# A change to a kernel

A Trainium2 kernel in Tile. Each change is traced through the code before it is run; then its result is given, and at the end why.

## The inputs

From the reference program:

~~~python
D_MODEL = 1024
BATCH = 1
SEQ = 512
DEPTH = 1
N_META = 16
EPS = 1e-6
DA_HEADS = 4
DA_HEAD_DIM = 64
DA_V_DIM = 2 * DA_HEAD_DIM
DA_WIDTH = DA_HEADS * DA_V_DIM
ROPE_THETA = 500000.0
ROPE_DIM = DA_HEAD_DIM // 4
Q_BLOCK = 128
GLA_HEADS = 4
GLA_DK = 64
GLA_DV = 128
GLA_WIDTH = GLA_HEADS * GLA_DV
GLA_GATE_RANK = 16
GLA_TAU = 16.0
GLA_CHUNK = 64
MIX_WIDTH = DA_WIDTH + GLA_WIDTH
IN_SIZES = (DA_HEADS * 2 * DA_HEAD_DIM, DA_HEADS * 2 * DA_HEAD_DIM, DA_WIDTH, GLA_HEADS * GLA_DK, GLA_HEADS * GLA_DK, GLA_WIDTH, GLA_WIDTH, GLA_GATE_RANK, GLA_GATE_RANK)
IN_WIDTH = sum(IN_SIZES)
PEER_HEADS = 8
PEER_NKEYS = 128
PEER_EXPERTS = PEER_NKEYS * PEER_NKEYS
PEER_KEY_DIM = 128
PEER_TOPK = 16
PEER_BLOCK = 256
kernel_name = 'hymba_diffattn_gla_peer_encoder'
_drawn_inputs = setup_inputs
def setup_inputs(seed: int = 0) -> dict:
    key = jax.random.key(seed)
    ks = jax.random.split(key, 24)
    nrm = lambda k, shape, s: jax.random.normal(k, shape, jnp.float32) * s
    gain = lambda k, shape: 1.0 + 0.02 * jax.random.normal(k, shape, jnp.float32)
    return {
        'x': nrm(ks[0], (BATCH, SEQ, D_MODEL), 1.0),
        'meta_tokens': nrm(ks[1], (N_META, D_MODEL), 1.0),
        'ln1_w': gain(ks[2], (DEPTH, D_MODEL)),
        'w_in': nrm(ks[3], (DEPTH, D_MODEL, IN_WIDTH), D_MODEL ** -0.5),
        'da_lambda_q1': nrm(ks[4], (DEPTH, DA_HEAD_DIM), 0.1),
        'da_lambda_k1': nrm(ks[5], (DEPTH, DA_HEAD_DIM), 0.1),
        'da_lambda_q2': nrm(ks[6], (DEPTH, DA_HEAD_DIM), 0.1),
        'da_lambda_k2': nrm(ks[7], (DEPTH, DA_HEAD_DIM), 0.1),
        'da_subln_w': gain(ks[8], (DEPTH, DA_V_DIM)),
        'gla_gate_w2_f': nrm(ks[9], (DEPTH, GLA_GATE_RANK, GLA_HEADS * GLA_DK), GLA_GATE_RANK ** -0.5),
        'gla_gate_b_f': nrm(ks[10], (DEPTH, GLA_HEADS * GLA_DK), 0.1),
        'gla_gate_w2_b': nrm(ks[11], (DEPTH, GLA_GATE_RANK, GLA_HEADS * GLA_DK), GLA_GATE_RANK ** -0.5),
        'gla_gate_b_b': nrm(ks[12], (DEPTH, GLA_HEADS * GLA_DK), 0.1),
        'gla_norm_w': gain(ks[13], (DEPTH, GLA_DV)),
        'w_out': nrm(ks[14], (DEPTH, MIX_WIDTH, D_MODEL), MIX_WIDTH ** -0.5),
        'ln2_w': gain(ks[15], (DEPTH, D_MODEL)),
        'peer_w_q': nrm(ks[16], (DEPTH, D_MODEL, PEER_HEADS * 2 * PEER_KEY_DIM), D_MODEL ** -0.5),
        'peer_sub_keys': nrm(ks[17], (DEPTH, PEER_HEADS, 2, PEER_NKEYS, PEER_KEY_DIM), PEER_KEY_DIM ** -0.5),
        'peer_u': nrm(ks[18], (DEPTH, PEER_EXPERTS, D_MODEL), D_MODEL ** -0.5),
        'peer_v': nrm(ks[19], (DEPTH, PEER_EXPERTS, D_MODEL), PEER_HEADS ** -0.5),
        'final_norm_w': gain(ks[20], (D_MODEL,)),
    }
def setup_inputs(seed=0):
    import zlib
    import numpy as np
    out = dict(_drawn_inputs(seed))
    spreads = {}
    factors = {'da_subln_w': 31.382,
     'gla_gate_b_f': 2.972,
     'gla_gate_b_b': 3.164,
     'gla_norm_w': 44.652,
     'final_norm_w': 25.839,
     'ln2_w': 18.465}
    for name, (base, spread) in spreads.items():
        noise = np.random.default_rng([zlib.crc32(name.encode()), seed]).standard_normal(out[name].shape)
        drawn = base * np.exp(spread * noise) if base else spread * noise
        out[name] = jnp.asarray(drawn.astype(out[name].dtype))
    for name, factor in factors.items():
        out[name] = (out[name] * factor).astype(out[name].dtype)
    return out
~~~

## The kernel

This version passes the check below. Parts that the changes do not touch are left out, as marked.

~~~python
import math
from contextlib import ExitStack
import numpy as np
import concourse.bass as bass
import concourse.tile as tile
from concourse import mybir
F32 = mybir.dt.float32
F32R = mybir.dt.float32r
F16 = mybir.dt.float16
BF = mybir.dt.bfloat16
I32 = mybir.dt.int32
I16 = mybir.dt.int16
U32 = mybir.dt.uint32
AF = mybir.ActivationFunctionType
ALU = mybir.AluOpType
AX = mybir.AxisListType
SYNC = mybir.DependencyInfo(mybir.DependencyClass.Sync, mybir.DependencyReason.DATA)
PSUM = bass.MemoryType.PSUM
DRAM = bass.MemoryType.DRAM
P = 128
D = 1024
KD = D // P
T = 512
NT = T // P
NM = 16
TM = T + NM
EPS = 1e-6
H = 4
LAM0 = 0.2
PH = 8
NK = 128
TOPK = 16
NE = NK * NK
LEVELS = [64, 32, 16, 8, 4, 2, 1]
ND = T - P
GS = 2.0 ** 14
SB = 3
AHEAD = 2
LAG = 3
GP = 0
C1 = 3.0
WB = 3
WL = 1
SC = 4
TK = 1, 1, 1, 1
TG = 6
TQ = 4
GA = 4
NSTG = 2
ET = 4
RI = 100
VS = 4
VR = 5
VG = 6
RA = 0.4
RV = 0.5
RUV = 2.6
LA = 40
NCAND = 80
G1 = 11
W0 = 2
TCA = {'schedule_with_timeline_sim': True}
WS = 3
ATAG = 'apa'
BL = 32
OB = 8
TE = 4
DN = 3
DM = 4
PF = 3, 13, 2
PG = 33, 49, 1
PU = 100
def _emit(ctx, tc, I, out, dbg=None, stop=None):
    nc = tc.nc
    dbg = dbg or {}
    def dump(name, src):
        if name in dbg:
            nc.sync.dma_start(out=dbg[name], in_=src)
    cst = ctx.enter_context(tc.tile_pool(name="cst", bufs=1))
    stm = ctx.enter_context(tc.tile_pool(name="stm", bufs=3))
    big = ctx.enter_context(tc.tile_pool(name="big", bufs=1))
    drm = ctx.enter_context(tc.tile_pool(name="drm", bufs=1, space=DRAM))
    psum = {}
    def bank(shape=(P, 512), tag="a"):
        pool, bufs = psum[tag]
        return pool.tile(list(shape), F32, name="bank" + tag, tag="bank" + tag, bufs=bufs)
    def load_c(name, shape, dt=F32):
        t_ = cst.tile(list(shape), dt, name=name)
        nc.sync.dma_start(out=t_, in_=I[name])
        return t_
    def load_b(name, n):
        t_ = cst.tile([P, n], F32, name=name)
        nc.sync.dma_start(out=t_, in_=I[name].to_broadcast([P, n]))
        return t_
    def fetch(src):
        raw = stm.tile([P, 1024], F32, name="raw", tag="raw", bufs=3)
        nc.sync.dma_start(out=raw, in_=src)
        return raw
    def stream(src, bufs=SB, eng=None, raw=None):
        raw = fetch(src) if raw is None else raw
        hi = stm.tile([P, 1024], F32R, name="hi", tag="hi", bufs=bufs)
        nc.scalar.copy(hi, raw)
        lo = stm.tile([P, 1024], F32R, name="lo", tag="lo", bufs=bufs)
        (eng or nc.vector).tensor_sub(lo, raw, hi.bitcast(F32))
        return hi, lo
    plan, ready = [], []
    def nxt():
        while plan and len(ready) < AHEAD + 1:
            ready.append(stream(*plan.pop(0)))
        return ready.pop(0)
    def mm3(o, ah, al, bh, bl, start, stop):
        nc.tensor.matmul(o, lhsT=ah, rhs=bh, start=start, stop=False)
        nc.tensor.matmul(o, lhsT=ah, rhs=bl, start=False, stop=False)
        return nc.tensor.matmul(o, lhsT=al, rhs=bh, start=False, stop=stop)
    def split(hi, lo, src, eng=None):
        nc.scalar.copy(hi, src)
        (eng or nc.vector).tensor_sub(lo, src, hi.bitcast(F32))
    def rstd(dst, ss, n):
        nc.scalar.activation(dst, ss, AF.Ln, scale=1.0 / n, bias=eps[:dst.shape[0]])
        nc.scalar.activation(dst, dst, AF.Exp, scale=-0.5)
        nc.vector.tensor_scalar(ss, ss, 1.0 / n, EPS, op0=ALU.mult, op1=ALU.add)
        nc.vector.tensor_mul(ss, ss, dst)
        nc.vector.scalar_tensor_tensor(ss, ss, -0.5, dst, op0=ALU.mult, op1=ALU.mult)
        nc.vector.scalar_tensor_tensor(dst, ss, 1.5, dst, op0=ALU.add, op1=ALU.mult)
    nc.scalar.preload_act_table_set("natural_log_exp_and_others")
    ident = cst.tile([P, P], F32, name="ident")
    eps = cst.tile([P, 1], F32, name="eps")
    nc.vector.memset(eps, EPS)
    hn0 = cst.tile([P, D], F32, name="hn0")
    acc0 = cst.tile([P, D], F32, name="acc0")
    idx = cst.tile([P, NK], I32, name="idx")
    sact = cst.tile([P, NK], F32, name="sact")
    ln2 = cst.tile([P, KD], F32, name="ln2")
    io16 = cst.tile([P, TOPK], F32, name="io16")
    act_hi = big.tile([P, KD, TM], F32R, name="act_hi", tag="act_hi")
    act_lo = big.tile([P, KD, TM], F32R, name="act_lo", tag="act_lo")
    hT_d = drm.tile([P, KD, ND], F32, name="hT_d")
    W_d = drm.tile([P, ND // BL, NK, BL], F32, name="W_d")
    A_d = drm.tile([P, NK, ND], F32, name="A_d")
    front = ExitStack()
    psf = ctx.enter_context(tc.tile_pool(name="psf", bufs=1, space=PSUM))
    psum.update(a=(psf, 4), g=(psf, 2), p=(psf, 2))
    f1 = front.enter_context(tc.tile_pool(name="f1", bufs=1))
    f2 = front.enter_context(tc.tile_pool(name="f2", bufs=2))
    def te(name, shape, dt=F32):
        return f2.tile(list(shape), dt, name=name, tag="te", bufs=TE)
    def tg(name, shape, dt=F32):
        return f2.tile(list(shape), dt, name=name, tag="tg", bufs=TG)
    def tq(name, shape, dt=F32):
        return f2.tile(list(shape), dt, name=name, tag="tq", bufs=TQ)
    def fx(name, shape, tag, dt=F32):
        return f1.tile(list(shape), dt, name=name, tag=tag)
    def top16(a, ai, sc):
        nc.vector.max(a[:, 0:8], sc)
        nc.vector.max_index(ai[:, 0:8], a[:, 0:8], sc)
        nc.vector.match_replace(sc, a[:, 0:8], sc, -3.0e38)
        nc.vector.max(a[:, 8:16], sc)
        nc.vector.max_index(ai[:, 8:16], a[:, 8:16], sc)
    def topk2(q, sm, cand, tf, eq, zs):
        ts_ = tsv[:, q].rearrange("p t h c r -> p (t h) c r")
        ti_ = tiv[:, q].rearrange("p t h c r -> p (t h) c r")
# ... lines 162 to 176 left out
        nc.vector.tensor_reduce(zs, gate, axis=AX.X, op=ALU.add)
        nc.vector.reciprocal(zs, zs)
        def th(v):
            return v.rearrange("p (t h) r -> p t h r", h=2)
        def dst(j):
            return sel[:, j, :, 2 * q:2 * q + 2, :]
        nc.vector.tensor_mul(dst(0), th(gate), th(zs[:, :, None].to_broadcast([P, PH, TOPK])))
# ... lines 184 to 209 left out
    GB = 32
    def gather(src, hk):
        r = gat[0]()
        g = nc.gpsimd.indirect_dma_start(out=r, out_offset=None, in_=src,
                                         in_offset=bass.IndirectOffsetOnAxis(ap=idx[:, hk:hk + 1], axis=0))
        if len(anchors) > 2:
            tc.add_manual_dep(g.ins, anchors[-3], SYNC, reason="pace")
        return r
    pend = []
    lag = [LAG]
    def use():
        half, hk, r = pend.pop(0)
        if half:
            nc.vector.scalar_tensor_tensor(acc0, r, sact[:, hk:hk + 1], acc0, op0=ALU.mult, op1=ALU.add)
            return
        nc.vector.tensor_tensor_reduce(r, r, hn0, scale=1.0, scalar=0.0, op0=ALU.mult, op1=ALU.add,
                                       accum_out=sact[:, hk:hk + 1])
        if hk % GB == GB - 1:
            w = slice(hk + 1 - GB, hk + 1)
            nc.scalar.activation(sact[:, w], sact[:, w], AF.Gelu)
            nc.vector.tensor_mul(sact[:, w], sact[:, w], gate0.rearrange("p h r -> p (h r)")[:, w])
    def flush():
        while pend:
            use()
    def sparse():
        for half in range(2):
            for hk in range(NK):
                if len(pend) > lag[0]:
                    use()
                pend.append((half, hk, gather(I["uv"[half]], hk)))
                yield
        flush()
    plan += [(I["win_n"][c],) for c in (4, 5)] + [(I["win_z"],)] + [(I["win_t"][c],) for c in range(8, 12)]
    plan += [(I["win_n"][c],) for c in (8, 9, 0, 1, 2, 3)] + [(I["win_t"][c],) for c in range(8)]
    plan += [(I["win_n"][c],) for c in (6, 7, 10, 11)]
    plan += [(I["wo"][c],) for c in range(8)]
    plan += [(I["wq"][c],) for c in range(16)]
    plan[:] = [(p_[0], SB, nc.gpsimd if PF[0] <= i < PF[1] and i % PF[2] == 0 or PG[0] <= i < PG[1] and i % PG[2] == 0 else None) for i, p_ in enumerate(plan)]
    ln1 = f1.tile([P, KD], F32, name="ln1")
    xT = [te("xT", [P, 2, TM]) for _ in range(KD // 2)]
    first = []
    nc.sync.dma_start(out=xT[0], in_=I["xT"][:, 0:2, :])
    nc.sync.dma_start(out=ln1, in_=I["ln1"])
    for c in range(1, KD // 2):
        if c < 3:
            first.append(fetch(plan[c - 1][0]))
        nc.sync.dma_start(out=xT[c], in_=I["xT"][:, 2 * c:2 * c + 2, :])
    xin = [fx("xa", [P, 2, D], "mixa"), fx("xb", [P, 2, D], "mixb"), fx("xm", [P, D], "grs")]
    for c in range(2):
        nc.sync.dma_start(out=xin[c], in_=I["x"][2 * c * P:2 * c * P + 2 * P, :].rearrange("(t p) d -> p t d", p=P))
    nc.sync.dma_start(out=xin[2][:NM], in_=I["meta"])
    nc.sync.dma_start(out=ident, in_=I["ident"])
    rsn = f1.tile([P, NT + 1], F32, name="rsn")
    nrs = f1.tile([P, NT + 1], F32, name="nrs")
    rsb = f1.tile([P, TM], F32, name="rsb")
    ss = f1.tile([P, NT + 1], F32, name="ss")
    nc.vector.memset(ss, 1.0)
    for k in range(KD):
        xk = xT[k // 2][:, k % 2, :]
        nc.scalar.activation(act_hi[:, k, :], xk, AF.Copy, scale=ln1[:, k:k + 1])
        nc.vector.scalar_tensor_tensor(act_lo[:, k, :], xk, ln1[:, k:k + 1], act_hi[:, k, :].bitcast(F32),
                                       op0=ALU.mult, op1=ALU.subtract)
        if k % 4 == 0:
            ready.append(stream(*plan.pop(0), raw=first[k // 4]))
    for t in range(NT + 1):
        r = P if t < NT else NM
# ... lines 276 to 279 left out
    def row_scale():
# ... lines 281 to 283 left out
        dm = f2.tile([NM, NM], F32, name="dm")
# ... lines 285 to 289 left out
        nc.tensor.matmul(b[:, :NM], lhsT=ones[:NM, :P], rhs=dm, start=True, stop=True)
        nc.scalar.copy(rsb[:, T:], b[:, :NM])
        nc.gpsimd.tensor_mul(ropc, ropc, rsb)
        nc.gpsimd.tensor_mul(rops, rops, rsb)
    nc.sync.dma_start(out=ln2, in_=I["ln2"])
    nc.sync.dma_start(out=io16, in_=I["iota"][:, :TOPK].to_broadcast([P, TOPK]))
    ropc = fx("ropc", [P, TM], "ropc")
    nc.sync.dma_start(out=ropc, in_=I["ropc"])
    rops = fx("rops", [P, TM], "rops")
    nc.sync.dma_start(out=rops, in_=I["rops"])
    rot = f1.tile([P, P], F32, name="rot")
    nc.sync.dma_start(out=rot, in_=I["rot"])
    def gemm_t(m, meta):
        hi, lo = nxt()
        hi = hi.rearrange("p (k m) -> p k m", m=P)
        lo = lo.rearrange("p (k m) -> p k m", m=P)
        res = []
        for w in ((slice(0, TM // 2), slice(TM // 2, TM)) if meta else (slice(0, T),)):
            b = bank(tag="g")[:m, :w.stop - w.start]
            for k in range(KD):
                mm3(b, hi[:, k, :m], lo[:, k, :m], act_hi[:, k, w], act_lo[:, k, w], k == 0, k == KD - 1)
            res.append((w, b))
        return res
    def proj_rope(c, meta, name):
        n = TM if meta else T
        raw = tq("rraw", [P, TM])
        dst = f1.tile([P, n], F32, name=name)
        for w, b in gemm_t(P, meta):
            nc.scalar.copy(raw[:, w], b)
            br = bank(tag="p")[:, :w.stop - w.start]
            nc.tensor.matmul(br, lhsT=rot, rhs=raw[:, w], start=True, stop=True)
            nc.vector.tensor_mul(dst[:, w], br, rops[:, w])
        nc.gpsimd.tensor_mul(raw[:, :n], raw[:, :n], ropc[:, :n])
        nc.vector.tensor_add(dst, dst, raw[:, :n])
        return dst
    def proj_half(c0, n, evac):
        parts = [nxt() for c in range(2)]
        for t in range(n):
            r = P if t < NT else NM
            cols = slice(t * P, t * P + r)
            b = bank(tag="g")
            for k in range(KD):
                hi, lo = parts[k // 4]
                w = slice((k % 4) * 256, (k % 4) * 256 + 256)
                mm3(b[:r, :256], act_hi[:, k, cols], act_lo[:, k, cols], hi[:, w], lo[:, w], k == 0, k == KD - 1)
            evac(t, r, b[:r, :256])
    lam4 = fx("lam4", [P, 4, 64], "S0")
    nc.sync.dma_start(out=lam4.rearrange("p a b -> p (a b)"), in_=I["lam"].to_broadcast([P, 256]))
    lsum = f1.tile([P, 2], F32, name="lsum")
# ... lines 339 to 343 left out
    nlam = f1.tile([P, 1], F32, name="nlam")
    nc.vector.tensor_sub(nlam, lsum[:, 1:2], lsum[:, 0:1])
    nc.vector.tensor_scalar(nlam, nlam, -LAM0, None, op0=ALU.add)
    subw = f1.tile([P, P], F32, name="subw")
    nc.sync.dma_start(out=subw, in_=I["subln"].to_broadcast([P, P]))
    nc.vector.tensor_scalar(subw, subw, 1.0 - LAM0, None, op0=ALU.mult)
    glan = f1.tile([P, P], F32, name="glan")
    nc.sync.dma_start(out=glan, in_=I["glan"].to_broadcast([P, P]))
    mixa = fx("mixa", [P, 4, T], "mixa")
    mixb = fx("mixb", [P, 4, T], "mixb")
    def attn_meta():
        smeta = f1.tile([P, 2, NT, H, NM], F32, name="smeta")
        mxm = f1.tile([P, 2, NT, H], F32, name="mxm")
        for c in range(2):
            rows = slice(64 * c, 64 * c + 64)
            b = bank(tag="p")
            for h in range(H):
                nc.tensor.matmul(b[2 * NM * h:2 * NM * (h + 1)], lhsT=kT[h][rows, T - NM:], rhs=qT[h][rows, :],
                                 start=True, stop=True)
            sT = tq("sT", [P, T])
            nc.scalar.copy(sT, b)
            b = bank((P, NT, H, 2 * NM), tag="p")
            for qt in range(NT):
                nc.tensor.transpose(out=b[:, qt].rearrange("p h m -> p (h m)"), in_=sT[:, qt * P:(qt + 1) * P],
                                    identity=ident)
            nc.scalar.copy(smeta[:, c], b[:, :, :, NM:])
        nc.vector.tensor_reduce(mxm, smeta, axis=AX.X, op=ALU.max)
        return smeta, mxm
    def attn_unit(qt, h, da, tag="a"):
        qc = slice(qt * P, (qt + 1) * P)
        s = [bank(tag=tag), bank(tag=tag)]
        sm = smeta[:, :, qt, h, :]
        for c in range(2):
            rows = slice(64 * c, 64 * c + 64)
            nc.tensor.matmul(s[c], lhsT=qT[h][rows, qc], rhs=kT[h][rows, :T], start=True, stop=True)
        mx = f2.tile([P, 2], F32, name="mx", bufs=4)
        for c in range(2):
            nc.vector.tensor_reduce(mx[:, c:c + 1], s[c], axis=AX.X, op=ALU.max)
        nb = f2.tile([P, 2], F32, name="nb", bufs=4)
        nc.vector.tensor_max(nb, mx, mxm[:, :, qt, h])
        nc.vector.tensor_scalar(nb, nb, -0.125, None, op0=ALU.mult)
        pr = te("pr", [P, 2, TM])
        z = f2.tile([P, 4], F32, name="zz", bufs=4)
        for c in range(2):
            nc.scalar.activation(pr[:, c, :T], s[c], AF.Exp, bias=nb[:, c:c + 1], scale=0.125,
                                 accum_out=z[:, c:c + 1])
            nc.scalar.activation(pr[:, c, T:], sm[:, c, :], AF.Exp, bias=nb[:, c:c + 1], scale=0.125,
                                 accum_out=z[:, 2 + c:3 + c])
        zt = f2.tile([P, 2], F32, name="zt", bufs=4)
        nc.vector.tensor_add(zt, z[:, 0:2], z[:, 2:4])
        rz = f2.tile([P, 2], F32, name="rz", bufs=4)
        nc.vector.reciprocal(rz, zt)
        sf = f2.tile([P, 1], F32, name="sf", bufs=4)
        nc.vector.scalar_tensor_tensor(sf, zt[:, 0:1], nlam, rz[:, 1:2], op0=ALU.mult, op1=ALU.mult)
        nc.vector.scalar_tensor_tensor(pr[:, 0, :], pr[:, 1, :], sf, pr[:, 0, :], op0=ALU.mult, op1=ALU.add)
        bt = s[0].rearrange("p (t n) -> p t n", n=P)
        btm = s[1][:, :P]
        bo = s[1][:, P:2 * P]
        for t in range(NT):
            nc.tensor.transpose(out=bt[:, t, :], in_=pr[:, 0, t * P:(t + 1) * P], identity=ident)
        nc.tensor.transpose(out=btm[:NM, :P], in_=pr[:, 0, T:], identity=ident)
        aT = tq("aT", [P, 4, P])
        aTm = f2.tile([NM, P], F32, name="aTm", bufs=3)
        nc.scalar.copy(aT, bt)
        nc.vector.tensor_copy(aTm, btm[:NM, :P])
        for t in range(NT + 1):
            nc.tensor.matmul(bo, lhsT=aT[:, t, :] if t < NT else aTm, rhs=vN[t][:P if t < NT else NM, h * P:(h + 1) * P],
                             start=(t == 0), stop=(t == NT))
        nc.scalar.activation(da[:, h, :], bo, AF.Copy, scale=rz[:, 0:1])
    def attn_fin(qt, da):
        ss = f2.tile([P, H], F32, name="ss4a")
        y = tq("dy", [P, H, P])
        for h in range(H):
            nc.vector.tensor_tensor_reduce(y[:, h, :], da[:, h, :], da[:, h, :], scale=1.0, scalar=0.0,
                                           op0=ALU.mult, op1=ALU.add, accum_out=ss[:, h:h + 1])
        rs = f2.tile([P, H], F32, name="rs4a")
        rstd(rs, ss, P)
        for h in range(H):
            nc.vector.scalar_tensor_tensor(y[:, h, :], da[:, h, :], rs[:, h:h + 1], subw, op0=ALU.mult, op1=ALU.mult)
        dump(f"da{qt}", y)
        b = bank((P, H, P), tag="g")
        for h in range(H):
            nc.tensor.transpose(out=b[:, h, :], in_=y[:, h, :], identity=ident)
        nc.scalar.copy(mixa[:, :, qt * P:(qt + 1) * P], b)
    w2 = tg("w2", [32, 512])
    nc.sync.dma_start(out=w2, in_=I["w2"])
    gb = f1.tile([P, 4], F32, name="gb")
    nc.sync.dma_start(out=gb, in_=I["gb"])
    msk = f1.tile([P, len(LEVELS), P], I16, name="msk")
    nc.sync.dma_start(out=msk, in_=I["msk"])
    ones = f1.tile([P, P + 1], F32, name="ones")
# ... lines 435 to 437 left out
        def ev(t, r, b):
            nc.scalar.activation(gv[:r, t, :], b, AF.Copy, scale=rsn[:r, t:t + 1])
# ... lines 440 to 457 left out
    zT = tg("zT", [32, TM])
    for w, b in gemm_t(32, True):
        nc.vector.tensor_mul(zT[:, w], b, rsb[:32, w])
    def proj_g(c, meta, scale, name):
        o = f1.tile([P, TM if meta else T], F32, name=name)
        for w, b in gemm_t(P, meta):
            nc.vector.scalar_tensor_tensor(o[:, w], b, scale, rsb[:, w], op0=ALU.mult, op1=ALU.mult)
        return o
    gk = [proj_g(8 + c, True, 1.0, f"gk{c}") for c in range(2)]
    gq = [proj_g(10 + c, False, 0.125, f"gq{c}") for c in range(2)]
    def proj_gr(pair):
        gr = fx(f"gr{pair}", [P, NT, 256], "grs")
        def ev(t, r, b):
            e = tq("sil", [P, 2, 256])
            nc.scalar.activation(e[:, 0], b, AF.Exp, scale=nrs[:, t:t + 1])
            nc.scalar.activation(e[:, 1], b, AF.Copy, scale=rsn[:, t:t + 1])
            nc.vector.tensor_scalar(e[:, 0], e[:, 0], 1.0, None, op0=ALU.add)
            nc.vector.reciprocal(e[:, 0], e[:, 0])
            nc.vector.tensor_mul(e[:, 1], e[:, 0], e[:, 1])
            nc.gpsimd.tensor_mul(gr[:, t, :].rearrange("p (h v) -> p h v", h=2),
                                 e[:, 1].rearrange("p (h v) -> p h v", h=2), glan[:, None, :].to_broadcast([P, 2, P]))
        proj_half(8 + 2 * pair, NT, ev)
        return gr
    def log_gate(dr, pair, n0, n1, garr):
        n = n1 - n0
        b = bank()
        nc.tensor.matmul(b[:, :n], lhsT=w2[:, dr * 256 + pair * P:dr * 256 + pair * P + P], rhs=zT[:, n0:n1],
                         start=True, stop=True)
        bias = gb[:, dr * 2 + pair:dr * 2 + pair + 1]
# ... lines 487 to 497 left out
    def gla_pair(pair):
        pre = []
        for dr in range(2):
            g = tg("garr", [P, 4, P + 1])
            log_gate(dr, pair, 0, T, g)
            pf = f1.tile([P, 4, P + 1], F32, name=f"pre{dr}")
# ... lines 504 to 507 left out
        gm = f2.tile([P, 1, NM + 1], F32, name="gm")
        log_gate(0, pair, T, TM, gm)
        Fm = f2.tile([P, NM + 1], F32, name="Fm")
# ... lines 511 to 513 left out
        AT = [fx(f"AT{hh}", [P, 4, P], f"AT{hh}") for hh in range(2)]
        def pairmm(q_, k_, hh):
            rows = slice(64 * hh, 64 * hh + 64)
            b = bank((P, 4, P))
            for c in range(4):
                cs = slice(c * P, (c + 1) * P)
                nc.tensor.matmul(b[:, c, :], lhsT=k_[rows, cs], rhs=q_[rows, cs], start=True, stop=True)
            return b
# ... lines 522 to 524 left out
        for li, s in enumerate(LEVELS):
            ef = te("ef", [P, 2, T])
            nb = P // (2 * s)
            E = ef[:, 0, :].rearrange("p (c b w s) -> p c b w s", c=4, b=nb, w=2)
# ... lines 529 to 548 left out
        gr = proj_gr(pair)
        yield
        qx, st = [], []
        for dr in range(2):
            A = pre[dr]
            ef = te("ef", [P, 2, T])
            E = ef[:, 0, :].rearrange("p (c w) -> p c w", c=4)
# ... lines 556 to 565 left out
            dt = f2.tile([P, 4], F32, name="dtot")
# ... lines 567 to 576 left out
            S = fx(f"S{dr}", [P, 4, P], f"S{dr}")
            if dr == 0:
                em = f2.tile([P, NM], F32, name="em")
# ... lines 580 to 584 left out
                kmn = f2.tile([NM, P], F32, name="kmn")
# ... lines 586 to 606 left out
        for hh in range(2):
# ... lines 608 to 620 left out
            ss = f2.tile([P, 4], F32, name="ss4")
# ... lines 622 to 624 left out
            rs = f2.tile([P, 4], F32, name="rs4")
            rstd(rs, ss, P)
            for c in range(4):
                nc.vector.scalar_tensor_tensor(y[:, c, :], go[:, c, :], rs[:, c:c + 1], gr[:, c, hc],
                                               op0=ALU.mult, op1=ALU.mult)
            dump(f"go{h}", y)
            b = bank((P, 4, P))
            for c in range(4):
                nc.tensor.transpose(out=b[:, c, :], in_=y[:, c, :], identity=ident)
            nc.scalar.copy(mixb[:, h, :], b.rearrange("p c n -> p (c n)"))
            yield
    for _ in gla_pair(0):
        pass
    vN = [f1.tile([P, 512], F32, name=f"vN{t}") for t in range(NT + 1)]
    for hf in range(2):
        def evv(t, r, b):
            nc.scalar.activation(vN[t][:r, hf * 256:hf * 256 + 256], b, AF.Copy, scale=rsn[:r, t:t + 1])
        proj_half(2 * hf, NT + 1, evv)
    kT = [proj_rope(c, True, f"kT{c}") for c in range(4)]
    qT = [proj_rope(4 + c, False, f"qT{c}") for c in range(4)]
    for h in range(H):
        dump(f"kT{h}", kT[h])
        dump(f"qT{h}", qT[h])
    for t in range(NT):
        dump(f"vN{t}", vN[t])
    smeta, mxm = attn_meta()
    gla1 = gla_pair(1)
    for _ in range(G1):
        next(gla1)
    ptag = ["gk0", "gk1", "gq0", "gq1", "AT0", "AT1", "S0", "S1"]
    mix_hi, mix_lo, hT, wos = [], [], [], []
    def wo_pass(c, ks):
        if c % 2 == 0:
            wos[:] = nxt()
        b = bank(tag="g")
        for j in range(4):
            w = slice(((c % 2) * 4 + j) * P, ((c % 2) * 4 + j + 1) * P)
            k = ks + j
            mm3(b, wos[0][:, w], wos[1][:, w], mix_hi[0][:, k, :], mix_lo[0][:, k, :], j == 0, j == 3)
        return b
    def wo_first(c):
        if c == 0:
            mix_hi.append(big.tile([P, KD, T], F32R, name="mix_hi", tag="act_hi"))
            mix_lo.append(big.tile([P, KD, T], F32R, name="mix_lo", tag="act_lo"))
            for k in range(4):
                split(mix_hi[0][:, 4 + k, :], mix_lo[0][:, 4 + k, :], mixb[:, k, :])
        xr = tq("xr", [P, T])
        nc.sync.dma_start(out=xr, in_=I["xT"][:, c, :T])
        b = wo_pass(c, 4)
        hc = fx(f"hT{c}", [P, T], ptag[c])
        nc.vector.tensor_add(hc, xr, b)
        hT.append(hc)
    da = None
    nw = 0
    for u in range(NT * H):
        if u % H == 0:
            da = tq("da", [P, H, P])
        attn_unit(u // H, u % H, da, ATAG[u % len(ATAG)])
        if u % H == H - 1:
            attn_fin(u // H, da)
        next(gla1, None)
        while nw < KD and u >= W0 + nw * WS:
            wo_first(nw)
            nw += 1
    for c in range(nw, KD):
        wo_first(c)
    for k in range(4):
        split(mix_hi[0][:, k, :], mix_lo[0][:, k, :], mixa[:, k, :])
    bs = bank()
    def wo_post(c, b):
        hc = hT[c]
        nc.vector.tensor_add(hc, hc, b)
        nc.sync.dma_start(out=hT_d[:, c, :], in_=hc[:, P:])
        sq = tq("sq", [P, T])
        nc.scalar.activation(sq, hc, AF.Square)
        nc.tensor.matmul(bs, lhsT=ones[:, :P], rhs=sq, start=(c == 0), stop=(c == KD - 1))
# ... lines 701 to 706 left out
    wo_post(*prev)
    def nat0(dst):
        for hf in range(2):
            b = bank((P, 4, P), tag="p")
            for k in range(4):
                nc.tensor.transpose(out=b[:, k, :], in_=hT[hf * 4 + k][:, :P], identity=ident)
            nc.scalar.copy(dst[:, hf * 512:hf * 512 + 512], b.rearrange("p k n -> p (k n)"))
# ... lines 714 to 718 left out
    hn_hi = big.tile([P, KD, T], F32R, name="hn_hi", tag="act_hi")
    hn_lo = big.tile([P, KD, T], F32R, name="hn_lo", tag="act_lo")
# ... lines 721 to 723 left out
    nat0(hn0)
    dump("hn0", hn0)
    front.close()
    if stop == "front":
        return
    w1 = ctx.enter_context(tc.tile_pool(name="w1", bufs=1))
    sel = w1.tile([P, 3, NT, PH, TOPK], F32, name="sel")
    gate0 = sel[:, 0, 0]
    w2p = ctx.enter_context(tc.tile_pool(name="w2p", bufs=2))
    mid = ExitStack()
    tk1 = mid.enter_context(tc.tile_pool(name="tk1", bufs=1))
    tk2 = mid.enter_context(tc.tile_pool(name="tk2", bufs=2))
    qst = ExitStack()
    qs = qst.enter_context(tc.tile_pool(name="qs", bufs=1))
    keys = qs.tile([P, 2 * PH, NK], F32, name="keys")
    nc.sync.dma_start(out=keys, in_=I["keys"])
    tsv = tk1.tile([P, PH // 2, NT, 2, 2, TOPK], F32, name="tsv")
    tiv = tk1.tile([P, PH // 2, NT, 2, 2, TOPK], U32, name="tiv")
    gat = [lambda: tk1.tile([P, D], F32, name="gat", tag="gat", bufs=GA)]
    def topk2w(q):
        def sm(name, dt=F32):
            return tk2.tile([P, PH, TOPK], dt, name="sm_" + name)
        return topk2(q, sm, tk2.tile([P, PH, NCAND], F32, name="cand"), tk2.tile([P, PH, 2, TOPK], BF, name="tf"),
                     tk1.tile([P, PH, TOPK, TOPK], BF, name="eq", tag="gat", bufs=GA), tk2.tile([P, PH], F32, name="zs"))
    tks = []
    for hp in range(2 * PH):
        q, hc = hp // 4, hp % 4
        hi, lo = nxt()
        hi = hi.rearrange("p (k m) -> p k m", m=P)
        lo = lo.rearrange("p (k m) -> p k m", m=P)
# ... lines 754 to 756 left out
        pq = qs.tile([P, T], F32, name="pq", bufs=2)
# ... lines 758 to 761 left out
        sc = qs.tile([P, NT, NK], F32, name="sc", bufs=SC)
# ... lines 763 to 767 left out
        for _ in range(TK[hc]):
# ... lines 769 to 771 left out
    wk = mid.enter_context(tc.tile_pool(name="wk", bufs=1))
    wk2 = mid.enter_context(tc.tile_pool(name="wk2", bufs=2))
    ioh = wk.tile([P, NK, 4], F16, name="ioh")
    iof = wk.tile([P, NK], F32, name="iof")
# ... lines 776 to 778 left out
    def residual(c2):
        hr = vp.tile([P, 2, ND], F32, name="hr", tag="vraw", bufs=VR)
        nc.sync.dma_start(out=hr, in_=hT_d[:, 2 * c2:2 * c2 + 2, :])
        for cc in range(2):
            c = 2 * c2 + cc
            for t in range(NT - 1):
                nc.tensor.matmul(vacc[t][c // 4][:, (c % 4) * P:(c % 4 + 1) * P], lhsT=hr[:, cc, t * P:(t + 1) * P],
                                 rhs=ident, start=False, stop=False, skip_group_check=True)
    def wbuild():
# ... lines 788 to 795 left out
        def prep(t, m0):
            if m0 == 0:
# ... lines 798 to 800 left out
                gT = wk2.tile([P, P], F32, name="gT")
                nc.scalar.activation(gT, tr[:, 0, :], AF.Copy, scale=GS)
                iT = wk2.tile([P, 2, P], F16, name="iT")
                nc.scalar.copy(iT, tr[:, 1:3, :])
                gh = wk2.tile([P, P], F16, name="gh")
                nc.vector.tensor_copy(gh, gT)
                gl = wk2.tile([P, P], F16, name="gl")
# ... lines 808 to 811 left out
            def tok(v):
                return v[:, m0:m0 + OB].rearrange("p (g q) -> p g q", q=4)[:, :, None, :].to_broadcast(sh)
            o12 = wk.tile([P, 2] + sh[1:], F16, name="o12", bufs=WB)
            for j in range(2):
                nc.vector.tensor_tensor(o12[:, j], tok(iT[:, j]), ioh[:, None, :, :].to_broadcast(sh), op=ALU.is_equal)
            ol = wk.tile(sh, F16, name="ol", bufs=WB)
            nc.vector.tensor_mul(ol, o12[:, 0], tok(gl))
            od = wk.tile(sh, F16, name="od", bufs=WB)
# ... lines 820 to 828 left out
        for n, (t, m0) in enumerate(steps):
# ... lines 830 to 833 left out
            if q0 == 0:
                stg = wk.tile([P, NK, BL], F32, name="stg", bufs=NSTG)
# ... lines 836 to 846 left out
    U, V = {}, {}
    gelus = []
    def u_split(i):
        if i < NK and i not in U:
            U[i] = stream(I["uT"][i], eng=nc.gpsimd if i < LA and i % PU != PU - 1 else None)
    def v_split(i):
        if i < NK and i not in V:
            raw = vp.tile([P, 1024], F32, name="vraw", tag="vraw", bufs=VR)
            nc.sync.dma_start(out=raw, in_=I["v"][i * P:(i + 1) * P, :])
            vhl = vp.tile([P, 2, 1024], F32R, name="vhl", bufs=3)
            V[i] = vhl[:, 0, :], vhl[:, 1, :]
            split(V[i][0], V[i][1], raw)
    def u_tile(i, spill):
# ... lines 860 to 868 left out
        act = w1.tile([P, ND], F32, name="act", bufs=3)
# ... lines 870 to 873 left out
    WI = 4
    vacc = []
    def v_tile(i, act, wt):
        gs_ = w2p.tile([P, ND], F32, name="gs_", tag="p2k", bufs=4)
        nc.vector.tensor_mul(gs_.rearrange("p (b n) -> p b n", n=BL), act.rearrange("p (b n) -> p b n", n=BL), wt)
        gh_ = w2p.tile([P, ND], F32R, name="gh_")
        gl_ = w2p.tile([P, ND], F32R, name="gl_")
# ... lines 881 to 894 left out
    def pull(n):
        credit[0] += n
        while credit[0] >= 1.0:
            credit[0] -= 1.0
            next(sp, None)
    def v_init():
        flush()
        mid.close()
        vp_ = ctx.enter_context(tc.tile_pool(name="vp", bufs=1))
        gat[0] = lambda: vp_.tile([P, D], F32, name="gat", tag="gat", bufs=VG)
        lag[0] = VG - 1
        vacc.extend([bank(tag="aap"[t]) for _ in range(2)] for t in range(NT - 1))
        return vp_
    WA = {}
    def w_load(b):
        if b * WI < NK and b not in WA:
            wa = vp.tile([P, 2, WI, ND], F32, name="wa", bufs=3)
            wt = wa[:, 0].rearrange("p w n -> p (w n)").rearrange("p (b w n) -> p b w n", w=WI, n=BL)
            nc.sync.dma_start(out=wt, in_=W_d[:, :, b * WI:b * WI + WI, :])
            if b * WI < LA:
                nc.sync.dma_start(out=wa[:, 1], in_=A_d[:, b * WI:b * WI + WI, :])
            WA[b] = wt, wa[:, 1]
# ... lines 917 to 954 left out
    for _ in sp:
        pass
    fnw = vp.tile([P, D], F32, name="fnw", tag="gat", bufs=VG)
    nc.sync.dma_start(out=fnw, in_=I["fnw"].to_broadcast([P, D]))
    def finish(t, src):
        o = vp.tile([P, D], F32, name="fo", tag="gat", bufs=VG)
        ss = w2p.tile([P, 2], F32, name="fss")
        for j, s_ in enumerate(src):
            nc.scalar.activation(o[:, j * 512:j * 512 + 512], s_, AF.Square, accum_out=ss[:, j:j + 1])
        rs = w2p.tile([P, 1], F32, name="frs")
        nc.vector.tensor_add(ss[:, 0:1], ss[:, 0:1], ss[:, 1:2])
        rstd(rs, ss[:, 0:1], D)
        for j, s_ in enumerate(src):
            w = slice(j * 512, j * 512 + 512)
            nc.vector.scalar_tensor_tensor(o[:, w], s_, rs, fnw[:, w], op0=ALU.mult, op1=ALU.mult)
        nc.sync.dma_start(out=out[t * P:(t + 1) * P, :], in_=o)
    pre = nc.scalar.preload_act_table_set("natural_log_exp_and_others")
    tc.add_manual_dep(pre.ins, gelus[-1], SYNC, reason="table")
# ... lines 973 to 975 left out
def _lay(inp):
# ... lines 977 to 979 left out
    def tcols(c0, n=P):
        return w[:, c0:c0 + n].reshape(KD, P, n).transpose(1, 0, 2)
# ... lines 982 to 1009 left out
    wo = a["w_out"][0]
# ... lines 1011 to 1016 left out
    o["u"] = u
    o["uT"] = u.reshape(NK, NK, KD, P).transpose(0, 3, 2, 1).reshape(NK, P, 1024)
    o["v"] = a["peer_v"][0]
    pos = np.concatenate([np.arange(NM, TM), np.arange(NM)]).astype(f)
    inv = np.power(f(500000.0), -np.arange(0, 16, 2, dtype=f) / f(16)).astype(f)
    ang = (pos[:, None] * inv[None, :]).astype(f)
    cs, sn = np.cos(ang).astype(f), np.sin(ang).astype(f)
    rc, rs = np.ones((P, TM), f), np.zeros((P, TM), f)
    rot = np.zeros((P, P), f)
    for c in range(2):
        for j in range(8):
            d0 = 64 * c + j
            rc[d0] = rc[d0 + 8] = cs[:, j]
            rs[d0] = rs[d0 + 8] = sn[:, j]
            rot[d0 + 8, d0] = -1.0
            rot[d0, d0 + 8] = 1.0
    o["ropc"], o["rops"], o["rot"] = rc, rs, rot
    m = np.zeros((P, len(LEVELS), P), np.int16)
    ii = np.arange(P)
    for li, s in enumerate(LEVELS):
        same = (ii[:, None] // (2 * s)) == (ii[None, :] // (2 * s))
        diff = (ii[:, None] // s) != (ii[None, :] // s)
        m[:, li, :] = same & diff
    o["msk"] = m
    o["ident"] = np.eye(P, dtype=f)
    o["iota"] = np.arange(NK, dtype=f).reshape(1, NK)
    return {k: np.ascontiguousarray(v) for k, v in o.items()}
def kernel(**inputs):
    import concourse.bacc as bacc
    from concourse.bass_utils import run_bass_kernel_spmd
    arrays = _lay(inputs)
    nc = bacc.Bacc("TRN2", target_bir_lowering=False, num_devices=1)
    I = {k: nc.dram_tensor(k, v.shape, mybir.dt.from_np(v.dtype), kind="ExternalInput").ap() for k, v in arrays.items()}
    out = nc.dram_tensor("out", (T, D), F32, kind="ExternalOutput").ap()
    with tile.TileContext(nc, **TCA) as tc, ExitStack() as ctx:
        _emit(ctx, tc, I, out)
    r = run_bass_kernel_spmd(nc, [arrays], core_ids=[0])
    return r.results[0]["out"].reshape(1, T, D)
~~~

## The check

Each version is built for the chip and then run in the instruction-level simulator with its race detector on. The run must end, and the outputs must be finite and agree with the reference within bounds. A version can fail by a data race, a semaphore race, a deadlock, NaN or inf, wrong values, a read of memory that it has not written, or a refusal by the build. The simulator fills memory that was never written with NaN and refuses most reads of bytes that still belong to an earlier tile. Tile gives a tile its slot at its first write; tiles of one tag take their slots in the order in which the code first writes them, while other ready work may be reordered; a deadlock over slots is found when the kernel is built.

## Change 1, to the kernel above

~~~diff
--- before.py
+++ after.py
@@ -57,14 +57,12 @@
 RUV = 2.6
 LA = 40
 NCAND = 80
-G1 = 11
-W0 = 2
 TCA = {'schedule_with_timeline_sim': True}
-WS = 3
+ORDER = 'vkqggkqggggvggugugugug' 'ukuwquwu' 'ukuwquwu' 'uwuwuwu'
 ATAG = 'apa'
 BL = 32
 OB = 8
-TE = 4
+TE = 3
 DN = 3
 DM = 4
 PF = 3, 13, 2
@@ -128,8 +126,6 @@
     nc.vector.memset(eps, EPS)
     hn0 = cst.tile([P, D], F32, name="hn0")
     acc0 = cst.tile([P, D], F32, name="acc0")
-    idx = cst.tile([P, NK], I32, name="idx")
-    sact = cst.tile([P, NK], F32, name="sact")
     ln2 = cst.tile([P, KD], F32, name="ln2")
     io16 = cst.tile([P, TOPK], F32, name="io16")
     act_hi = big.tile([P, KD, TM], F32R, name="act_hi", tag="act_hi")
@@ -240,9 +236,20 @@
                 yield
         flush()
     plan += [(I["win_n"][c],) for c in (4, 5)] + [(I["win_z"],)] + [(I["win_t"][c],) for c in range(8, 12)]
-    plan += [(I["win_n"][c],) for c in (8, 9, 0, 1, 2, 3)] + [(I["win_t"][c],) for c in range(8)]
-    plan += [(I["win_n"][c],) for c in (6, 7, 10, 11)]
-    plan += [(I["wo"][c],) for c in range(8)]
+    plan += [(I["win_n"][c],) for c in (8, 9)]
+    cnt = dict.fromkeys("vkqguw", 0)
+    for step in ORDER + "w" * (KD - ORDER.count("w")):
+        n = cnt[step]
+        cnt[step] += 1
+        if step == "v":
+            plan += [(I["win_n"][c],) for c in (2 * n, 2 * n + 1)]
+        elif step in "kq":
+            plan += [(I["win_t"][n + 4 * "kq".index(step)],)]
+        elif step == "g" and n == 7:
+            plan += [(I["win_n"][c],) for c in (6, 7, 10, 11)]
+        elif step == "w" and n % 2 == 0:
+            plan += [(I["wo"][n // 2],)]
+    plan += [(I["wo"][c],) for c in range(4, 8)]
     plan += [(I["wq"][c],) for c in range(16)]
     plan[:] = [(p_[0], SB, nc.gpsimd if PF[0] <= i < PF[1] and i % PF[2] == 0 or PG[0] <= i < PG[1] and i % PG[2] == 0 else None) for i, p_ in enumerate(plan)]
     ln1 = f1.tile([P, KD], F32, name="ln1")
@@ -261,7 +268,7 @@
     nc.sync.dma_start(out=ident, in_=I["ident"])
     rsn = f1.tile([P, NT + 1], F32, name="rsn")
     nrs = f1.tile([P, NT + 1], F32, name="nrs")
-    rsb = f1.tile([P, TM], F32, name="rsb")
+    rsb = fx("rsb", [P, TM], "rr1")
     ss = f1.tile([P, NT + 1], F32, name="ss")
     nc.vector.memset(ss, 1.0)
     for k in range(KD):
@@ -297,8 +304,8 @@
     nc.sync.dma_start(out=ropc, in_=I["ropc"])
     rops = fx("rops", [P, TM], "rops")
     nc.sync.dma_start(out=rops, in_=I["rops"])
-    rot = f1.tile([P, P], F32, name="rot")
-    nc.sync.dma_start(out=rot, in_=I["rot"])
+    rrs = [fx("rr0", [P, TM], "rr0")]
+    nc.gpsimd.memset(rrs[0], 0.0)
     def gemm_t(m, meta):
         hi, lo = nxt()
         hi = hi.rearrange("p (k m) -> p k m", m=P)
@@ -310,18 +317,27 @@
                 mm3(b, hi[:, k, :m], lo[:, k, :m], act_hi[:, k, w], act_lo[:, k, w], k == 0, k == KD - 1)
             res.append((w, b))
         return res
-    def proj_rope(c, meta, name):
+    def proj_rope(c, meta):
         n = TM if meta else T
         raw = tq("rraw", [P, TM])
-        dst = f1.tile([P, n], F32, name=name)
+        dst = tq("rdst", [P, TM])
         for w, b in gemm_t(P, meta):
             nc.scalar.copy(raw[:, w], b)
-            br = bank(tag="p")[:, :w.stop - w.start]
-            nc.tensor.matmul(br, lhsT=rot, rhs=raw[:, w], start=True, stop=True)
-            nc.vector.tensor_mul(dst[:, w], br, rops[:, w])
+        rr = rrs[c % 2]
+        for d in range(0, P, 64):
+            nc.sync.dma_start(out=rr[d:d + 8, :n], in_=raw[d + 8:d + 16, :n])
+            nc.sync.dma_start(out=rr[d + 8:d + 16, :n], in_=raw[d:d + 8, :n])
+        nc.vector.tensor_mul(dst[:, :n], rr[:, :n], rops[:, :n])
         nc.gpsimd.tensor_mul(raw[:, :n], raw[:, :n], ropc[:, :n])
-        nc.vector.tensor_add(dst, dst, raw[:, :n])
-        return dst
+        nc.vector.tensor_add(dst[:, :n], dst[:, :n], raw[:, :n])
+        st_ = [f2.tile([P, T], F32R, name=f"st{'qk'[meta]}{j}") for j in range(2)]
+        lo = f2.tile([P, T], F32R, name="stl") if meta else tq("sql", [P, T], F32R)
+        for j in range(2):
+            r, x = slice(64 * j, 64 * j + 64), slice(64 - 64 * j, 128 - 64 * j)
+            nc.scalar.copy(st_[j][r], dst[r, :T])
+            nc.gpsimd.tensor_sub(lo[r], dst[r, :T], st_[j][r].bitcast(F32))
+            nc.sync.dma_start(out=st_[j][x].bitcast(F32), in_=(st_[j] if meta else lo)[r].bitcast(F32))
+        return dst, st_, lo
     def proj_half(c0, n, evac):
         parts = [nxt() for c in range(2)]
         for t in range(n):
@@ -351,36 +367,42 @@
     nc.sync.dma_start(out=glan, in_=I["glan"].to_broadcast([P, P]))
     mixa = fx("mixa", [P, 4, T], "mixa")
     mixb = fx("mixb", [P, 4, T], "mixb")
-    def attn_meta():
-        smeta = f1.tile([P, 2, NT, H, NM], F32, name="smeta")
-        mxm = f1.tile([P, 2, NT, H], F32, name="mxm")
+    smeta = f1.tile([P, H, NT, 2, NM], F32, name="smeta")
+    mxm = f1.tile([P, H, NT, 2], F32, name="mxm")
+    def proj_k(h):
+        dst, ks, kl = proj_rope(h, True)
+        kb = f2.tile([P, 2 * NM], F32, name="kb")
+        nc.gpsimd.memset(kb, 0.0)
         for c in range(2):
-            rows = slice(64 * c, 64 * c + 64)
-            b = bank(tag="p")
-            for h in range(H):
-                nc.tensor.matmul(b[2 * NM * h:2 * NM * (h + 1)], lhsT=kT[h][rows, T - NM:], rhs=qT[h][rows, :],
-                                 start=True, stop=True)
-            sT = tq("sT", [P, T])
-            nc.scalar.copy(sT, b)
-            b = bank((P, NT, H, 2 * NM), tag="p")
-            for qt in range(NT):
-                nc.tensor.transpose(out=b[:, qt].rearrange("p h m -> p (h m)"), in_=sT[:, qt * P:(qt + 1) * P],
-                                    identity=ident)
-            nc.scalar.copy(smeta[:, c], b[:, :, :, NM:])
-        nc.vector.tensor_reduce(mxm, smeta, axis=AX.X, op=ALU.max)
-        return smeta, mxm
+            nc.gpsimd.tensor_copy(kb[64 * c:64 * c + 64, c * NM:c * NM + NM], dst[64 * c:64 * c + 64, T:])
+        return ks, kl, kb
+    def proj_q(h, kb):
+        dst, qs_, _ = proj_rope(4 + h, False)
+        b = bank(tag="p")
+        nc.tensor.matmul(b[:2 * NM], lhsT=kb, rhs=dst[:, :T], start=True, stop=True)
+        sT = tq("sT", [2 * NM, T])
+        nc.scalar.copy(sT, b[:2 * NM])
+        b = bank((P, NT, 2, NM), tag="p")
+        for t in range(NT):
+            nc.tensor.transpose(out=b[:, t].rearrange("p c m -> p (c m)"), in_=sT[:, t * P:(t + 1) * P],
+                                identity=ident[:2 * NM, :2 * NM])
+        nc.scalar.copy(smeta[:, h], b)
+        nc.vector.tensor_reduce(mxm[:, h], smeta[:, h], axis=AX.X, op=ALU.max)
+        return qs_
     def attn_unit(qt, h, da, tag="a"):
         qc = slice(qt * P, (qt + 1) * P)
         s = [bank(tag=tag), bank(tag=tag)]
-        sm = smeta[:, :, qt, h, :]
+        sm = smeta[:, h, qt]
+        qs_, ks, kl = qkv[h]
         for c in range(2):
             rows = slice(64 * c, 64 * c + 64)
-            nc.tensor.matmul(s[c], lhsT=qT[h][rows, qc], rhs=kT[h][rows, :T], start=True, stop=True)
+            nc.tensor.matmul(s[c], lhsT=qs_[c][rows, qc], rhs=kl[rows, :], start=True, stop=False)
+            nc.tensor.matmul(s[c], lhsT=qs_[c][:, qc], rhs=ks[c], start=False, stop=True)
         mx = f2.tile([P, 2], F32, name="mx", bufs=4)
         for c in range(2):
             nc.vector.tensor_reduce(mx[:, c:c + 1], s[c], axis=AX.X, op=ALU.max)
         nb = f2.tile([P, 2], F32, name="nb", bufs=4)
-        nc.vector.tensor_max(nb, mx, mxm[:, :, qt, h])
+        nc.vector.tensor_max(nb, mx, mxm[:, h, qt])
         nc.vector.tensor_scalar(nb, nb, -0.125, None, op0=ALU.mult)
         pr = te("pr", [P, 2, TM])
         z = f2.tile([P, 4], F32, name="zz", bufs=4)
@@ -403,28 +425,27 @@
             nc.tensor.transpose(out=bt[:, t, :], in_=pr[:, 0, t * P:(t + 1) * P], identity=ident)
         nc.tensor.transpose(out=btm[:NM, :P], in_=pr[:, 0, T:], identity=ident)
         aT = tq("aT", [P, 4, P])
-        aTm = f2.tile([NM, P], F32, name="aTm", bufs=3)
+        aTm = f2.tile([NM, P], F32, name="aTm", bufs=2)
         nc.scalar.copy(aT, bt)
         nc.vector.tensor_copy(aTm, btm[:NM, :P])
         for t in range(NT + 1):
             nc.tensor.matmul(bo, lhsT=aT[:, t, :] if t < NT else aTm, rhs=vN[t][:P if t < NT else NM, h * P:(h + 1) * P],
                              start=(t == 0), stop=(t == NT))
-        nc.scalar.activation(da[:, h, :], bo, AF.Copy, scale=rz[:, 0:1])
-    def attn_fin(qt, da):
-        ss = f2.tile([P, H], F32, name="ss4a")
-        y = tq("dy", [P, H, P])
-        for h in range(H):
-            nc.vector.tensor_tensor_reduce(y[:, h, :], da[:, h, :], da[:, h, :], scale=1.0, scalar=0.0,
-                                           op0=ALU.mult, op1=ALU.add, accum_out=ss[:, h:h + 1])
-        rs = f2.tile([P, H], F32, name="rs4a")
+        nc.scalar.activation(da[:, qt, :], bo, AF.Copy, scale=rz[:, 0:1])
+    def attn_fin(h, da):
+        ss = f2.tile([P, NT], F32, name="ss4a")
+        y = tq("dy", [P, NT, P])
+        for t in range(NT):
+            nc.vector.tensor_tensor_reduce(y[:, t, :], da[:, t, :], da[:, t, :], scale=1.0, scalar=0.0,
+                                           op0=ALU.mult, op1=ALU.add, accum_out=ss[:, t:t + 1])
+        rs = f2.tile([P, NT], F32, name="rs4a")
         rstd(rs, ss, P)
-        for h in range(H):
-            nc.vector.scalar_tensor_tensor(y[:, h, :], da[:, h, :], rs[:, h:h + 1], subw, op0=ALU.mult, op1=ALU.mult)
-        dump(f"da{qt}", y)
-        b = bank((P, H, P), tag="g")
-        for h in range(H):
-            nc.tensor.transpose(out=b[:, h, :], in_=y[:, h, :], identity=ident)
-        nc.scalar.copy(mixa[:, :, qt * P:(qt + 1) * P], b)
+        for t in range(NT):
+            nc.vector.scalar_tensor_tensor(y[:, t, :], da[:, t, :], rs[:, t:t + 1], subw, op0=ALU.mult, op1=ALU.mult)
+        b = bank((P, NT, P), tag="g")
+        for t in range(NT):
+            nc.tensor.transpose(out=b[:, t, :], in_=y[:, t, :], identity=ident)
+        nc.scalar.copy(mixa[:, h, :], b.rearrange("p t n -> p (t n)"))
     w2 = tg("w2", [32, 512])
     nc.sync.dma_start(out=w2, in_=I["w2"])
     gb = f1.tile([P, 4], F32, name="gb")
@@ -465,14 +486,20 @@
         return o
     gk = [proj_g(8 + c, True, 1.0, f"gk{c}") for c in range(2)]
     gq = [proj_g(10 + c, False, 0.125, f"gq{c}") for c in range(2)]
+    rrs.append(fx("rr1", [P, TM], "rr1"))
+    nc.gpsimd.memset(rrs[1], 0.0)
     def proj_gr(pair):
         gr = fx(f"gr{pair}", [P, NT, 256], "grs")
         def ev(t, r, b):
             e = tq("sil", [P, 2, 256])
             nc.scalar.activation(e[:, 0], b, AF.Exp, scale=nrs[:, t:t + 1])
-            nc.scalar.activation(e[:, 1], b, AF.Copy, scale=rsn[:, t:t + 1])
-            nc.vector.tensor_scalar(e[:, 0], e[:, 0], 1.0, None, op0=ALU.add)
-            nc.vector.reciprocal(e[:, 0], e[:, 0])
+            nc.scalar.activation(e[:, 1], b, AF.Copy, scale=nrs[:, t:t + 1])
+            y = gr[:, t, :]
+            nc.scalar.activation(y, e[:, 0], AF.Ln, bias=1.0)
+            nc.scalar.activation(y, y, AF.Exp, scale=-1.0)
+            nc.vector.tensor_scalar(e[:, 0], e[:, 0], 1.0, 1.0e30, op0=ALU.add, op1=ALU.min)
+            nc.vector.tensor_mul(e[:, 0], e[:, 0], y)
+            nc.vector.scalar_tensor_tensor(e[:, 0], e[:, 0], -2.0, y, op0=ALU.add, op1=ALU.mult)
             nc.vector.tensor_mul(e[:, 1], e[:, 0], e[:, 1])
             nc.gpsimd.tensor_mul(gr[:, t, :].rearrange("p (h v) -> p h v", h=2),
                                  e[:, 1].rearrange("p (h v) -> p h v", h=2), glan[:, None, :].to_broadcast([P, 2, P]))
@@ -636,21 +663,11 @@
     for _ in gla_pair(0):
         pass
     vN = [f1.tile([P, 512], F32, name=f"vN{t}") for t in range(NT + 1)]
-    for hf in range(2):
+    def proj_v(hf):
         def evv(t, r, b):
             nc.scalar.activation(vN[t][:r, hf * 256:hf * 256 + 256], b, AF.Copy, scale=rsn[:r, t:t + 1])
         proj_half(2 * hf, NT + 1, evv)
-    kT = [proj_rope(c, True, f"kT{c}") for c in range(4)]
-    qT = [proj_rope(4 + c, False, f"qT{c}") for c in range(4)]
-    for h in range(H):
-        dump(f"kT{h}", kT[h])
-        dump(f"qT{h}", qT[h])
-    for t in range(NT):
-        dump(f"vN{t}", vN[t])
-    smeta, mxm = attn_meta()
     gla1 = gla_pair(1)
-    for _ in range(G1):
-        next(gla1)
     ptag = ["gk0", "gk1", "gq0", "gq1", "AT0", "AT1", "S0", "S1"]
     mix_hi, mix_lo, hT, wos = [], [], [], []
     def wo_pass(c, ks):
@@ -674,19 +691,29 @@
         hc = fx(f"hT{c}", [P, T], ptag[c])
         nc.vector.tensor_add(hc, xr, b)
         hT.append(hc)
-    da = None
-    nw = 0
-    for u in range(NT * H):
-        if u % H == 0:
-            da = tq("da", [P, H, P])
-        attn_unit(u // H, u % H, da, ATAG[u % len(ATAG)])
-        if u % H == H - 1:
-            attn_fin(u // H, da)
-        next(gla1, None)
-        while nw < KD and u >= W0 + nw * WS:
-            wo_first(nw)
-            nw += 1
-    for c in range(nw, KD):
+    qkv, kps, da = [], [], None
+    cnt = dict.fromkeys("vkqguw", 0)
+    for step in ORDER:
+        n = cnt[step]
+        cnt[step] += 1
+        if step == "v":
+            proj_v(n)
+        elif step == "k":
+            kps.append(proj_k(n))
+        elif step == "q":
+            ks, kl, kb = kps[n]
+            qkv.append((proj_q(n, kb), ks, kl))
+        elif step == "g":
+            next(gla1)
+        elif step == "w":
+            wo_first(n)
+        else:
+            if n % NT == 0:
+                da = f2.tile([P, NT, P], F32, name="da")
+            attn_unit(n % NT, n // NT, da, ATAG[n % len(ATAG)])
+            if n % NT == NT - 1:
+                attn_fin(n // NT, da)
+    for c in range(cnt["w"], KD):
         wo_first(c)
     for k in range(4):
         split(mix_hi[0][:, k, :], mix_lo[0][:, k, :], mixa[:, k, :])
@@ -729,6 +756,8 @@
     w1 = ctx.enter_context(tc.tile_pool(name="w1", bufs=1))
     sel = w1.tile([P, 3, NT, PH, TOPK], F32, name="sel")
     gate0 = sel[:, 0, 0]
+    idx = w1.tile([P, NK], I32, name="idx")
+    sact = w1.tile([P, NK], F32, name="sact")
     w2p = ctx.enter_context(tc.tile_pool(name="w2p", bufs=2))
     mid = ExitStack()
     tk1 = mid.enter_context(tc.tile_pool(name="tk1", bufs=1))
@@ -1022,15 +1051,12 @@
     ang = (pos[:, None] * inv[None, :]).astype(f)
     cs, sn = np.cos(ang).astype(f), np.sin(ang).astype(f)
     rc, rs = np.ones((P, TM), f), np.zeros((P, TM), f)
-    rot = np.zeros((P, P), f)
     for c in range(2):
         for j in range(8):
             d0 = 64 * c + j
             rc[d0] = rc[d0 + 8] = cs[:, j]
-            rs[d0] = rs[d0 + 8] = sn[:, j]
-            rot[d0 + 8, d0] = -1.0
-            rot[d0, d0 + 8] = 1.0
-    o["ropc"], o["rops"], o["rot"] = rc, rs, rot
+            rs[d0], rs[d0 + 8] = -sn[:, j], sn[:, j]
+    o["ropc"], o["rops"] = rc, rs
     m = np.zeros((P, len(LEVELS), P), np.int16)
     ii = np.arange(P)
     for li, s in enumerate(LEVELS):
~~~

### Trace

1. Hunks in order.
 - Constants: `ORDER` replaces `G1`, `W0` and `WS`; `TE` goes from 4 to 3.
 - `idx` and `sact` move from `cst` to `w1`.
 - The stream `plan` is built from `ORDER`.
 - `rsb` takes tag `rr1`. `rot` goes; `rr0` and `rr1` are zeroed tiles.
 - `proj_rope` swaps rows by DMA and makes hi/lo pairs (`stq0/1`, `stk0/1`, `stl`, `sql`).
 - `proj_k` and `proj_q` replace `attn_meta`; `smeta` and `mxm` are head-major.
 - `attn_unit` uses two F32R matmuls per score bank; `attn_fin` works per head.
 - `proj_gr` computes the sigmoid from Ln, Exp and a Newton step.
 - The driver interleaves v, k, q, g, u and w steps. `_lay` puts the sign into `rops`.

2. Does `TE = 3` starve the four `xT` tiles? `xT[3]` waits for `xT[0]`, which is read by the k=0 and k=1 scalings. Those need `ln1`, whose DMA is issued second on sync, before the blocked one. Nothing they need comes after `xT[3]`. For `ef` and `pr`, part of the users lies in the left-out lines of gla_pair, so no claim is made there.

3. Rotation sign. Before, output row d0 was `-raw[d0+8]*sn` and row d0+8 was `raw[d0]*sn`. Now `rr[d:d+8]` takes `raw[d+8:d+16]` and is multiplied by `rs[d0] = -sn`; `rr[d+8:d+16]` takes `raw[d:d+8]` and is multiplied by `+sn`. These agree. The other rows are read by `tensor_mul(dst[:, :n], rr[:, :n], ...)`; both memsets write them, so no NaN enters. The `rr1` memset follows the printed `rsb` reads in `zT` and `proj_g`.

4. Score algebra. For q, `st_[j][r]` holds the hi part of half j, and the other half `x` holds its lo part. For k, `ks[c]` holds hi in both halves. The full 128-row matmul gives qhi·khi + qlo·khi, and the 64-row one with `kl[rows]` adds qhi·klo. The first has `start=True`, the second `start=False, stop=True`, one group per bank. The DMA copies between partition halves stay in SBUF, which DMA may access. Half tiles start at partitions 0 and 64.

5. Meta scores. `kb` is zeroed, then block-filled: rows 0–63 into columns 0–15, rows 64–127 into columns 16–31. The product has 32 rows, transposed with `ident[:32, :32]` and viewed as (c, m). `smeta[:, h, t, c, m]` has the same order, and `sm[:, c, :]` reads it so. This closes.

6. Sigmoid. With d = 1+e, y ≈ 1/d. `(d*y - 2)*y` equals -1/d after a Newton step, and `e[:, 1]` is now scaled by `nrs`, evidently the negated `rsn`, since the Exp of the old sigmoid used it. The signs cancel. The value is right.

7. How many `g` steps? `ORDER` holds 2+4+2+4 = 12. Some yields are in left-out lines. Seven levels, one after `proj_gr`, two for `dr` and two for `hh` would give 12 and would fit `n == 7` for the (6,7,10,11) weights, but this is not printed in full.

8. Driver order, by hand. The tail is `ukuwquwu`, `ukuwquwu`, `uwuwuwu`. With indices: u4 k2 u5 w0 q2 u6 w1 u7, then u8 k3 u9 w2 q3 u10 w3 u11, then u12 w4 u13 w5 u14 w6 u15, and w7 afterwards. So w0 is written before q2, k3 and q3. The K/Q split tiles with two slots each: k2 needs head 0's tiles, whose last reader is u3; k3 needs head 1's, last read by u7. Both precede, so those are fine.

9. What does w0 write? `wo_first(0)` makes `mix_hi` with `tag="act_hi"` and `mix_lo` with `tag="act_lo"` in pool `big`, which has `bufs=1`. The first write is `split(mix_hi[0][:, 4 + k, :], ...)`. It needs the only slot of tag `act_hi`, held by the tile `act_hi` until all of its accessors finish.

10. Who still reads `act_hi`? q2, k3 and q3 all go through `gemm_t`, whose `mm3(b, hi[:, k, :m], lo[:, k, :m], act_hi[:, k, w], act_lo[:, k, w], ...)` names the old tiles. So `mix_hi` cannot be written until these three projections are done. In the version before, all `proj_rope` calls ran before the attention loop, so no `kT` or `qT` projection followed `wo_first(0)`; the new order removes that.

11. Is this merely a delay, or a cycle? The scheduler could move q2 ahead of w0 if nothing else ties them. Look at the PSUM tag: `wo_pass` does `b = bank(tag="g")`, and `gemm_t` does `bank(tag="g")` too, with two slots. Tiles of one tag are first written in code order. The w0 bank's first write is `mm3(b, wos[0]..., mix_hi[0][:, k, :], ...)`, which needs `mix_hi`. The q2 banks come later in that tag, so their first write follows w0's.

12. The chain closes: w0's matmul waits for the split into `mix_hi`; the split waits for the release of `act_hi`; the release waits for q2's matmuls; q2's first matmul writes a `g` bank that comes after w0's in tag order. A second slot of `g` does not help, because the order of first writes holds w0 first. This is a cycle on every schedule.

13. Could some line break it? `act_hi` is not rebound in the printed lines, `big` stays at `bufs=1`, and the diff gives `mix_hi` no other tag. The `hi`/`lo` stream slots add pressure: wo0 is held until w1 while q2, k3, wo1 and q3 follow. With slots taken from a free pool that alone would pass, so it is not the deciding wait.

14. Other refusals first? `raw`, `rdst`, `sql` and `sT` share tag `tq` of four slots and release in turn. `idx` and `sact` are in `w1`, opened before the gather code is used in the printed lines. The SBUF total cannot be formed from the printed lines; `TE` and `cst` shrink while the split tiles grow. DMA into F32R tiles goes through an F32 bitcast on both sides, so no cast arises; whether the builder objects is unknown.

15. Weighing. The arithmetic traces correctly. The one fault found is the slot cycle between `mix_hi`, `act_hi` and the `g` banks, certain by the tag rules and met while the kernel is built. The forecast is a deadlock, with a builder refusal as a smaller alternative.

Verdict before the run: it deadlocks (chance of passing: 5 in 100).

### Result

The version deadlocked.

~~~text
DeadlockException: Deadlock detected!
Tile mix_hi_2639 (needed by I-2641, InstTensorCopy from kernel.py::114) is waiting for a slot of tag 'act_hi' of pool 'big' (bufs=1); all of that tag's slots are held by act_hi_74.
Tile hi_2676 (needed by I-2677, InstTensorCopy from kernel.py::100) is waiting for a slot of tag 'hi' (without tag= or offset=, a tile's tag is its name) of pool 'stm' (bufs=3); all of that tag's slots are held by hi_2006, hi_2523, hi_2653.
Tile raw_3039 (needed by I-3040, InstDMACopy from kernel.py::95) is waiting for a slot of tag 'raw' (without tag= or offset=, a tile's tag is its name) of pool 'stm' (bufs=3); all of that tag's slots are held by raw_2674, raw_2896, raw_3016.
If the tiles on a line above must be live at the same time, raise bufs= for their tag or give some of them another tag.
  line 1077, in kernel: with tile.TileContext(nc, **TCA) as tc, ExitStack() as ctx:
~~~

## Trying a fix

Steps 9 to 12 found this: mix_hi_2639 is w0's tile, and act_hi_74 is what q2, k3 and q3 still read. The hi and raw lines are the stream queue backing up behind it. A repair can place every w after q3; new tags would cost 32 KiB per partition.

~~~diff
--- before.py
+++ after.py
@@ -59,5 +59,5 @@
 NCAND = 80
 TCA = {'schedule_with_timeline_sim': True}
-ORDER = 'vkqggkqggggvggugugugug' 'ukuwquwu' 'ukuwquwu' 'uwuwuwu'
+ORDER = 'vkqggkqggggvggugugugug' 'ukuquu' 'ukuquu' 'uwwuwwuwwuw'
 ATAG = 'apa'
 BL = 32
~~~

With q3 before w0, every reader of the old activations can finish before the split needs their slots. ORDER also builds plan, so the weight tiles follow. It still holds 16 u and 12 g; seven w lie inside it and w7 follows. K and Q tiles keep their slot order. The risks are a fault hidden behind the deadlock, such as the SBUF total, the left-out weight order of gla_pair, or precision. A pass is more likely than not. Chance of passing: 77 in 100.

The patched version passed the check.

The run confirms that this `ORDER` builds and meets the check's bounds; it does not test the `g`-bank link alone, and the patched version was not run on a chip. The patch cures the fault and keeps the rest of the change. It gives up the interleaving of w0 to w3 with the units of heads 1 and 2. It waits longer than needed: w0 could stand directly after q3, before `u10`.

## Why change 1 failed

The rule is that a tile in a one-slot tag can be written only after the last use of the tile before it. A shared tag adds the second half: its tiles are first written in code order, so a reader of the old tile cannot overtake the new one there. The kernel before the change ran every `proj_rope` before its attention loop, which protected the same `wo_first` lines.

On a chip. The build stops while the instructions are being ordered, so no program exists and nothing reaches a chip.

The trace in hindsight. Steps 9 to 12 decided it, and they hold. The message confirms the first wait by name; the `g` link rests on the given tag rule.

Step 4 names the 128-row matmul first, but in the code the 64-row one with `kl[rows]` is issued first and carries `start=True`; the sum is the same. Step 7 is a guess from left-out yields, and step 6 takes `nrs` as the negated `rsn` from unprinted lines.

The patched version, which keeps the rest of the change, passed the check, so the F32R bitcast DMA and the SBUF total that step 14 left open are accepted by the build.

To carry over. When an interleaving is driven by an order string, find for each tile that reuses a one-slot tag the last reader of the earlier tile, and see whether this reader comes before the reuse in the code. Where it comes after, look for anything that holds it behind the new tile's use, such as another tag that both write and whose first writes go in code order; with such a tie the order deadlocks.
